# PEER phase (phase_c): start-up order on the tensor engine between the sub-key transposes, the first row transposes and the routing of the first block

A Trainium2 kernel in raw Bass, reviewed for correctness before it was run.

## The reference

~~~python
import jax, jax.numpy as jnp
from jax import lax
import numpy as np
D_MODEL = 1024
BATCH = 1
SEQ = 1024
DEPTH = 1
DEC_BATCH = 1
DEC_SEQ = 64
PAST_LEN = 128
CHUNK = 64
D_MIX = D_MODEL
D_ATTN = D_MIX // 2
D_CONV = D_MIX - D_ATTN
HEAD_DIM = 64
N_HEADS = D_ATTN // HEAD_DIM
CONV_WIDTH = 31
CONV_STATE = CONV_WIDTH - 1
Q_BLOCK = 128
PEER_HEADS = 8
PEER_NKEYS = 128
PEER_EXPERTS = PEER_NKEYS * PEER_NKEYS
PEER_QDIM = 256
PEER_HALF = PEER_QDIM // 2
PEER_TOPK = 16
PEER_TOK_BLOCK = 128
D_IN_PROJ = 3 * D_ATTN + N_HEADS + 2 * D_CONV
RMS_EPS = 1e-6
LN_EPS = 1e-5
kernel_name = 'hymba_conformer_fox_peer_stream_step'
def rms_norm(x, g):
    xf = x.astype(jnp.float32)
    y = xf * lax.rsqrt(jnp.mean(xf * xf, axis=-1, keepdims=True) + RMS_EPS)
    return (y * g.astype(jnp.float32)).astype(x.dtype)
def layer_norm(x, g, b):
    xf = x.astype(jnp.float32)
    mu = jnp.mean(xf, axis=-1, keepdims=True)
    xc = xf - mu
    var = jnp.mean(xc * xc, axis=-1, keepdims=True)
    y = xc * lax.rsqrt(var + LN_EPS) * g.astype(jnp.float32) + b.astype(jnp.float32)
    return y.astype(x.dtype)
def fox_attention(q, k, v, logf, k_past, v_past, logf_past):
    B, T, H, Dh = q.shape
    P = k_past.shape[1]
    L = P + T
    k_all = jnp.concatenate([k_past, k], axis=1).astype(jnp.float32)
    v_all = jnp.concatenate([v_past, v], axis=1).astype(jnp.float32)
    c_all = jnp.cumsum(jnp.concatenate([logf_past, logf], axis=1).astype(jnp.float32), axis=1)
    c_k = jnp.transpose(c_all, (0, 2, 1))
    key_pos = jnp.arange(L)
    qb = Q_BLOCK if T % Q_BLOCK == 0 else T
    nb = T // qb
    scale = HEAD_DIM ** -0.5
    q_blocks = jnp.transpose((q.astype(jnp.float32) * scale).reshape(B, nb, qb, H, Dh), (1, 0, 2, 3, 4))
    cq_blocks = jnp.transpose(c_all[:, P:].reshape(B, nb, qb, H), (1, 0, 3, 2))
    qpos_blocks = (P + jnp.arange(T)).reshape(nb, qb)
    def one_block(args):
        q_blk, cq, qpos = args
        s = jnp.einsum('bqhd,bkhd->bhqk', q_blk, k_all)
        s = s + cq[..., :, None] - c_k[:, :, None, :]
        s = jnp.where(key_pos[None, None, None, :] <= qpos[None, None, :, None], s, -jnp.inf)
        p = jax.nn.softmax(s, axis=-1)
        return jnp.einsum('bhqk,bkhd->bqhd', p, v_all)
    o = lax.map(one_block, (q_blocks, cq_blocks, qpos_blocks))
    return jnp.transpose(o, (1, 0, 2, 3, 4)).reshape(B, T, H * Dh).astype(q.dtype)
def conv_module(a, gate, conv_past, w_dw, b_dw, ln_g, ln_b):
    u = a * jax.nn.sigmoid(gate)
    u_full = jnp.concatenate([conv_past.astype(u.dtype), u], axis=1)
    y = lax.conv_general_dilated(u_full, w_dw[:, None, :].astype(u.dtype), window_strides=(1,),
                                 padding='VALID', dimension_numbers=('NWC', 'WIO', 'NWC'),
                                 feature_group_count=u.shape[-1])
    y = layer_norm(y + b_dw, ln_g, ln_b)
    return jax.nn.silu(y), u_full[:, -CONV_STATE:]
def peer_ffn(x, w_pq, sub_keys, u_emb, v_emb):
    B, T, D = x.shape
    n = B * T
    pad = (-n) % PEER_TOK_BLOCK
    xt = jnp.pad(x.reshape(n, D), ((0, pad), (0, 0)))
    nb = xt.shape[0] // PEER_TOK_BLOCK
    keys = sub_keys.astype(jnp.float32)
    def block(xb):
        t = xb.shape[0]
        q = (xb @ w_pq).astype(jnp.float32).reshape(t, PEER_HEADS, 2, PEER_HALF)
        s = jnp.einsum('thpd,phkd->thpk', q, keys)
        top_s, top_i = lax.top_k(s, PEER_TOPK)
        cand_s = (top_s[:, :, 0, :, None] + top_s[:, :, 1, None, :]).reshape(t, PEER_HEADS, PEER_TOPK * PEER_TOPK)
        cand_i = (top_i[:, :, 0, :, None] * PEER_NKEYS + top_i[:, :, 1, None, :]).reshape(t, PEER_HEADS, PEER_TOPK * PEER_TOPK)
        best_s, best_j = lax.top_k(cand_s, PEER_TOPK)
        expert = jnp.take_along_axis(cand_i, best_j, axis=-1)
        g = jax.nn.softmax(best_s, axis=-1)
        h = jnp.einsum('td,thkd->thk', xb, u_emb[expert])
        act = (g * jax.nn.gelu(h.astype(jnp.float32), approximate=False)).astype(xb.dtype)
        return jnp.einsum('thk,thkd->td', act, v_emb[expert])
    out = lax.map(block, xt.reshape(nb, PEER_TOK_BLOCK, D))
    return out.reshape(nb * PEER_TOK_BLOCK, D)[:n].reshape(B, T, D)
def hybrid_layer(x, k_past, v_past, logf_past, conv_past, g_mix, w_in, b_f, w_dw, b_dw, ln_g, ln_b,
                 w_out, g_ffn, w_pq, sub_keys, u_emb, v_emb):
    B, T, _ = x.shape
    h = rms_norm(x, g_mix)
    z = h @ w_in
    o1 = D_ATTN; o2 = 2 * D_ATTN; o3 = 3 * D_ATTN; o4 = o3 + N_HEADS; o5 = o4 + D_CONV
    q, k, v, f_logit, a, gate = jnp.split(z, [o1, o2, o3, o4, o5], axis=-1)
    q = q.reshape(B, T, N_HEADS, HEAD_DIM)
    k = k.reshape(B, T, N_HEADS, HEAD_DIM)
    v = v.reshape(B, T, N_HEADS, HEAD_DIM)
    logf = jax.nn.log_sigmoid((f_logit + b_f).astype(jnp.float32))
    attn = fox_attention(q, k, v, logf, k_past, v_past, logf_past)
    conv, conv_state = conv_module(a, gate, conv_past, w_dw, b_dw, ln_g, ln_b)
    x = x + jnp.concatenate([attn, conv], axis=-1) @ w_out
    x = x + peer_ffn(rms_norm(x, g_ffn), w_pq, sub_keys, u_emb, v_emb)
    return x, k, v, logf.astype(x.dtype), conv_state
def setup_inputs(seed: int = 0) -> dict:
    key = jax.random.key(seed)
    ks = jax.random.split(key, 24)
    f32 = jnp.float32
    nrm = lambda i, shape, s: jax.random.normal(ks[i], shape, f32) * s
    return {
        'x_prompt': nrm(0, (BATCH, SEQ, D_MODEL), 1.0),
        'x_sample': nrm(1, (DEC_BATCH, DEC_SEQ, D_MODEL), 1.0),
        'cache_k': nrm(2, (DEPTH, DEC_BATCH, PAST_LEN, N_HEADS, HEAD_DIM), 1.0),
        'cache_v': nrm(3, (DEPTH, DEC_BATCH, PAST_LEN, N_HEADS, HEAD_DIM), 1.0),
        'cache_logf': jax.nn.log_sigmoid(3.0 + nrm(4, (DEPTH, DEC_BATCH, PAST_LEN, N_HEADS), 0.5)),
        'state_conv': nrm(5, (DEPTH, DEC_BATCH, CONV_STATE, D_CONV), 0.5),
        'g_mix': 1.0 + nrm(6, (DEPTH, D_MODEL), 0.01),
        'w_in': nrm(7, (DEPTH, D_MODEL, D_IN_PROJ), D_MODEL ** -0.5),
        'b_f': 3.0 + nrm(8, (DEPTH, N_HEADS), 0.5),
        'w_dw': nrm(9, (DEPTH, CONV_WIDTH, D_CONV), CONV_WIDTH ** -0.5),
        'b_dw': nrm(10, (DEPTH, D_CONV), 0.01),
        'ln_g': 1.0 + nrm(11, (DEPTH, D_CONV), 0.01),
        'ln_b': nrm(12, (DEPTH, D_CONV), 0.01),
        'w_out': nrm(13, (DEPTH, D_MIX, D_MODEL), D_MIX ** -0.5),
        'g_ffn': 1.0 + nrm(14, (DEPTH, D_MODEL), 0.01),
        'w_pq': nrm(15, (DEPTH, D_MODEL, PEER_HEADS * PEER_QDIM), D_MODEL ** -0.5),
        'sub_keys': nrm(16, (DEPTH, 2, PEER_HEADS, PEER_NKEYS, PEER_HALF), PEER_HALF ** -0.5),
        'u_emb': nrm(17, (DEPTH, PEER_EXPERTS, D_MODEL), D_MODEL ** -0.5),
        'v_emb': nrm(18, (DEPTH, PEER_EXPERTS, D_MODEL), PEER_HEADS ** -0.5),
        'g_final': 1.0 + nrm(19, (D_MODEL,), 0.01),
    }
def reference(x_prompt, x_sample, cache_k, cache_v, cache_logf, state_conv, g_mix, w_in, b_f, w_dw, b_dw,
              ln_g, ln_b, w_out, g_ffn, w_pq, sub_keys, u_emb, v_emb, g_final):
    xp, xs = x_prompt, x_sample
    bp = xp.shape[0]
    kp_l, vp_l, fp_l, cp_l, ks_l, vs_l, fs_l, cs_l = [], [], [], [], [], [], [], []
    for l in range(DEPTH):
        w = (g_mix[l], w_in[l], b_f[l], w_dw[l], b_dw[l], ln_g[l], ln_b[l], w_out[l], g_ffn[l],
             w_pq[l], sub_keys[l], u_emb[l], v_emb[l])
        empty_kv = jnp.zeros((bp, 0, N_HEADS, HEAD_DIM), xp.dtype)
        empty_f = jnp.zeros((bp, 0, N_HEADS), jnp.float32)
        zero_conv = jnp.zeros((bp, CONV_STATE, D_CONV), xp.dtype)
        xp, kp, vp, fp, cp = hybrid_layer(xp, empty_kv, empty_kv, empty_f, zero_conv, *w)
        xs, ks_, vs_, fs_, cs_ = hybrid_layer(xs, cache_k[l], cache_v[l], cache_logf[l], state_conv[l], *w)
        kp_l.append(kp); vp_l.append(vp); fp_l.append(fp); cp_l.append(cp)
        ks_l.append(ks_); vs_l.append(vs_); fs_l.append(fs_); cs_l.append(cs_)
    y_prompt = rms_norm(xp, g_final)
    y_sample = rms_norm(xs, g_final)
    return (y_prompt, y_sample,
            jnp.stack(kp_l), jnp.stack(vp_l), jnp.stack(fp_l), jnp.stack(cp_l),
            jnp.stack(ks_l), jnp.stack(vs_l), jnp.stack(fs_l), jnp.stack(cs_l))
_drawn_inputs = setup_inputs
def setup_inputs(seed=0):
    import zlib
    import numpy as np
    out = dict(_drawn_inputs(seed))
    spreads = {}
    factors = {'cache_logf': 178.624,
     'g_mix': 4.077,
     'b_dw': 11.899,
     'ln_g': 25.58,
     'ln_b': 26.133,
     'g_ffn': 17.059,
     'g_final': 181.68,
     'cache_k': 3.908,
     'cache_v': 3.18}
    for name, (base, spread) in spreads.items():
        noise = np.random.default_rng([zlib.crc32(name.encode()), seed]).standard_normal(out[name].shape)
        drawn = base * np.exp(spread * noise) if base else spread * noise
        out[name] = __import__('jax').numpy.asarray(drawn.astype(out[name].dtype))
    for name, factor in factors.items():
        out[name] = (out[name] * factor).astype(out[name].dtype)
    return out
~~~

## The kernel before

This version failed with a data race:

~~~text
PsumBankConflict: PSUM bank conflict (core 0): Activation READ(ps) and the earlier PE WRITE(ps) both use PSUM bank 5, partitions 0-31, and nothing orders them: the earlier instruction is PE instruction #1968 and engine Activation is only synchronized with PE instructions through #1964. Two engines may not access one 2048-byte PSUM bank within the same 32-partition quadrant at the same time, reads included and whether or not their bytes overlap (here partitions 0-127 on PE and 0-127 on Activation): the bank is one single-ported RAM per partition and the hardware does not arbitrate. On trn2 the NEFF runs to completion and NRT reports TRAINIUM_NC_ERROR_TYPE_PSUM_COLLISION (NRT_EXEC_COMPLETED_WITH_ERR, code 1004), a colliding read can return corrupted data and a colliding Activation or DVE write is mostly dropped; measured for every pairing of a PE write, an Activation read or write and a DVE read or write in one block, clean across quadrants and across banks. Order the two with a semaphore wait, or put them on different banks. (neuron-cc's scheduler fences such pairs, in a pass concourse does not run; Tile serializes the accesses to each PSUM bank.)
Prior Instruction I-5927 :  PE Matmult out=[dt.float32@ps_set+2944:[[4096, 128], [1, 128]]] in=[dt.float32@ident_set:[[128, 128], [1, 128]], dt.float32@xn_next_set+384:[[1024, 128], [1, 128]]] start_tensor_calc=True stop_tensor_calc=True is_transpose=True tile_size=(128, 128) tile_position=(0, 0) 
[cut]
~~~

Parts that the change does not touch are left out, as marked.

~~~python
from contextlib import ExitStack
from types import SimpleNamespace
import numpy as np
import concourse.bass as bass
from concourse import mybir
F32 = mybir.dt.float32
U32 = mybir.dt.uint32
ALU = mybir.AluOpType
ACT = mybir.ActivationFunctionType
AX = mybir.AxisListType
P = 128
BANK = 512
MASKED = -1e30
RMS_EPS = 1e-6
LN_EPS = 1e-5
class Chain:
    def __init__(self, eng, sem, base=0, held=None):
        self.eng, self.sem, self.base, self.n, self.held = eng, sem, base, 0, held
    def wait(self, sem, value):
        self.eng.wait_ge(sem, value)
        if self.held is not None:
            self.eng.sem_inc(self.held, 1)
# ... lines 23 to 50 left out
def build(nc, x_prompt, x_sample, cache_k, cache_v, cache_logf, state_conv, g_mix, w_in, b_f, w_dw, b_dw,
# ... lines 52 to 56 left out
    d.x1 = nc.dram_tensor("x1_rows", (s.NB + 1, P, s.D), F32, kind="Internal").ap()
    d.xn2 = nc.dram_tensor("xn2_rows", (s.NB + 1, P, s.D), F32, kind="Internal").ap()
    d.peer = nc.dram_tensor("peer_rows", (s.NB + 1, P, s.D), F32, kind="Internal").ap()
    with ExitStack() as ctx:
        g = SimpleNamespace()
        g.ident = ctx.enter_context(nc.sbuf_tensor("ident", [P, P], F32))
        g.neg_half = ctx.enter_context(nc.sbuf_tensor("neg_half", [P, 1], F32))
        g.ps = ctx.enter_context(nc.psum_tensor("ps", [P, 8, BANK], F32))
# ... lines 65 to 70 left out
def caches(nc, s, ctx):
    c = SimpleNamespace()
    def sb(name, shape):
        return ctx.enter_context(nc.sbuf_tensor(name, shape, F32))
# ... lines 75 to 83 left out
def phase_a(nc, s, d, g, c):
    with ExitStack() as ctx:
        def sb(name, shape):
            return ctx.enter_context(nc.sbuf_tensor(name, shape, F32))
        def sem(name):
            return ctx.enter_context(nc.semaphore(name))
        COLS = {}
# ... lines 91 to 94 left out
        ORDER = ("gate", "a", "f", "q", "k", "v")
        NPROJ = len(ORDER)
        HALO = s.TAPS - 1
# ... lines 98 to 123 left out
        NVEC = s.DCH + 3 * s.CCH
# ... lines 125 to 162 left out
        BLOCKS = s.NB + 1
        HB, GATE, A_, F_, Q_, K_, V_ = 0, 2, 3, 4, 5, 6, 7
        BANK_OF = {"gate": GATE, "a": A_, "f": F_, "q": Q_, "k": K_, "v": V_}
        KTB, UTB = 2, 0
        PAST = 1
# ... lines 168 to 221 left out
        def _(pool):
# ... lines 223 to 236 left out
            SETUP_LINKS = chain.n
            LINKS = 3
# ... lines 239 to 270 left out
        def _(act):
# ... lines 272 to 327 left out
            SETUP_LINKS, LINKS = chain.n, 2
# ... lines 329 to 390 left out
        def _(dve):
# ... lines 392 to 420 left out
            SETUP_LINKS, LINKS = chain.n, s.TAPS * s.CCH + 1
# ... lines 422 to 429 left out
def phase_b(nc, s, d, g, c):
    with ExitStack() as ctx:
        def sb(name, shape):
            return ctx.enter_context(nc.sbuf_tensor(name, shape, F32))
        def sem(name):
            return ctx.enter_context(nc.semaphore(name))
        HALF = s.NB // 2
        SPAN = HALF * P
# ... lines 438 to 480 left out
        H = s.H
        BLOCKS = s.NB + 1
# ... lines 483 to 521 left out
        def _(pool):
# ... lines 523 to 527 left out
            SETUP_LINKS, LINKS = chain.n, 4
# ... lines 529 to 656 left out
        def _(dve):
# ... lines 658 to 660 left out
            LINKS = H + 3
# ... lines 662 to 669 left out
                    nc.vector.tensor_scalar(ntop[:, h:h + 1], top[:, h:h + 1], -1.0, None, ALU.mult).then_inc(top_ready, 1)
                dve.wait_ge(c_staged, b + 1)
                row_max(0)
                row_max(1)
                dve.wait_ge(y_psum, b + 2)
                chain.link(nc.vector.bn_stats(stats[:, :], ps[:, T_, :]))
                dve.sem_inc(dve_held, 1)
                nc.vector.bn_aggr(mv[:, :], stats[:, :]).then_inc(mv_ready, 1)
                dve.wait_ge(mv_ready, b + 1)
                dve.wait_ge(lnr_ready, b + 1)
                nc.vector.tensor_scalar(z[:, :], ps[:, T_, :], mv[:, 0:1], lnr[:, 0:1], ALU.subtract, ALU.mult).then_inc(z_ready, 1)
                for h in range(H):
                    if nkb > HALF:
                        dve.wait_ge(pT_psum, H * b + h + 1)
                        nc.vector.tensor_copy(probsT[:, BANK:nkb * P], ps[:, PT_ + 1, 0:nkb * P - BANK]).then_inc(pTd_ready, 1)
                    if h + 2 < H:
                        row_max(h + 2)
                    if h == 1:
                        dve.wait_ge(sig_ready, b + 1)
                        for i in range(s.CCH):
                            ins = nc.vector.tensor_scalar(yn[:, i, :], ps[:, T_, i * P:(i + 1) * P], c.ln_g[:, i:i + 1],
                                                          c.ln_b[:, i:i + 1], ALU.mult, ALU.add)
                        chain.link(ins)
                        nc.vector.tensor_tensor(out=catT[:, s.CCH:s.DCH, :], in0=yn[:, :, :], in1=sig[:, :, :],
                                                op=ALU.mult).then_inc(conv_ready, 1)
                dve.wait_ge(pv_psum, H * (b + 1))
                chain.link(nc.vector.reciprocal(rinv[:, :], rs[:, :]))
                nc.vector.tensor_tensor(out=o[:, :].rearrange("p (h e) -> p h e", e=s.HD),
                                        in0=ps[:, O_, :].rearrange("p (h e) -> p h e", e=s.HD),
                                        in1=rinv[:, :].unsqueeze(2).broadcast_to([P, H, s.HD]), op=ALU.mult).then_inc(o_ready, 1)
                dve.wait_ge(x1_psum, b + 1)
                dve.wait_ge(x_here, 16 * (b + 1))
                dve.wait_ge(x1_stored, 16 * (b + 1))
                dve.wait_ge(xn_ready, b + 1)
                nc.vector.tensor_tensor(out=x1[:, :], in0=ps[:, X1_:X1_ + 2, :].rearrange("p a n -> p (a n)"), in1=xres[:, :],
                                        op=ALU.add).then_inc(x1_ready, 1)
                dve.wait_ge(x1_ready, b + 2)
                nc.vector.tensor_tensor_reduce(out=sq[:, :], in0=x1[:, :], in1=x1[:, :], scale=1.0, scalar=0.0, op0=ALU.mult,
                                               op1=ALU.add, accum_out=rms[:, 0:1]).then_inc(ss_ready, 1)
                assert chain.n == LINKS
            over_blocks(dve, body)
def phase_c(nc, s, d, g):
    with ExitStack() as ctx:
        def sb(name, shape, dt=F32):
            return ctx.enter_context(nc.sbuf_tensor(name, shape, dt))
        def sem(name):
            return ctx.enter_context(nc.semaphore(name))
        K, PH = s.K, s.PH
        RING = 8
        DIAGS = 4
        AHEAD = 6
        PAIR = 2 * s.HALF
        NEG = -3.0e38
        w_pq = sb("w_pq_sb", [P, s.DCH, PH * PAIR])
        keysT = sb("sub_keysT", [P, 2, PH, s.NKEYS])
        xn_next = sb("xn_next", [P, s.D])
        xn = sb("xn_c", [P, s.D])
        xnT = sb("xnT_c", [P, s.DCH, P])
        u_rows = sb("u_rows", [P, RING, s.D])
        v_rows = sb("v_rows", [P, RING, s.D])
        keys = v_rows[:, 0:2, :].rearrange("p a n -> p (a n)").rearrange("p (x e) -> p x e", e=s.HALF)
        q = sb("q_c", [P, PAIR])
        qT = sb("qT_c", [P, 2, P])
        half_s = sb("half_scores", [P, 2, 2, s.NKEYS])
        left = sb("left_scores", [P, 2, s.NKEYS])
        top = sb("top_scores", [P, 2, K])
        top_i = sb("top_keys", [P, 2, K], U32)
        top_f = sb("top_keys_f", [P, 2, K])
        cand = sb("cand", [P, K, K])
        cand_left = sb("cand_left", [P, K, K])
        best = sb("best", [P, K])
        best_j = sb("best_j", [P, K], U32)
        ij = sb("best_ij", [P, 2, K], U32)
        ij_f = sb("best_ij_f", [P, 2, K])
        hit = sb("hit", [P, 2, K, K])
        key_f = sb("best_key_f", [P, 2, K])
        nbest = sb("neg_best", [P, 1])
        count = sb("count_to_k", [P, K])
        experts = sb("experts", [P, PH, K], U32)
        exps = sb("gate_exps", [P, PH, K])
        expsum = sb("gate_sums", [P, PH])
        gate_inv = sb("gate_inv", [P, 1])
        dots = sb("dots", [P, 2, K])
        gelu = sb("gelu_c", [P, 2, K])
        act_w = sb("act_c", [P, 2, K])
        diag = sb("diag", [P, DIAGS, P])
        zeros = sb("zeros_c", [P, BANK])
        out_rows = sb("out_rows", [P, s.D])
        w_here, keys_here, xn_here = sem("w_here_c"), sem("keys_here"), sem("xn_here")
        consts = sem("consts_c")
        keys_psum, keys_ready = sem("keys_psum"), sem("keys_ready")
        xn_moved, xnT_psum, xnT_ready = sem("xn_moved"), sem("xnT_psum"), sem("xnT_ready")
        q_psum, q_out, qT_psum, qT_out, s_psum, s_out, s_used = (
            sem(n + "_c") for n in ("q_psum", "q_out", "qT_psum", "qT_out", "s_psum", "s_out", "s_used"))
        best_ready, exps_ready, experts_ready = sem("best_ready"), sem("exps_ready"), sem("experts_ready")
        u_here = [sem(f"u_here{i}") for i in range(RING)]
        v_here = [sem(f"v_here{i}") for i in range(RING)]
        u_used, v_used = sem("u_used"), sem("v_used")
        gelu_ready, act_ready, diag_ready = sem("gelu_ready"), sem("act_ready"), sem("diag_ready")
        sum_psum, out_ready, out_stored = sem("sum_psum"), sem("out_ready"), sem("out_stored")
        dve_chain, dve_held, pool_held = sem("dve_chain_c"), sem("dve_held_c"), sem("pool_held_c")
        ps = g.ps
        ACC_, Q_, QT_, S_, XT_ = 0, 2, 3, 4, 5
        USES = K // RING
        U_FREE, V_FREE = RING, RING + K
        def head_pairs(eng, body):
            with eng.Fori(0, PH // 2) as j:
                for parity in range(2):
                    body(j * 2 + parity, parity)
        block = ctx.enter_context(nc.Block())
        @block.sync
        def _(sp):
            sp.dma_start(xn_next[:, :], d.xn2[0]).then_inc(xn_here, 16)
            for p in range(2):
                sp.dma_start(keys[:, p * PH:(p + 1) * PH, :], d.sub_keys[0, p].rearrange("h k e -> k h e")).then_inc(keys_here, 16)
            sp.dma_start(w_pq[:, :, :], d.w_pq[0].rearrange("(c p) n -> p c n", p=P)).then_inc(w_here, 16)
            sp.sem_inc(out_stored, 16)
            xn_rows = d.xn2.rearrange("b p n -> (b p) n")
            out_dram = d.peer.rearrange("b p n -> (b p) n")
            with sp.Fori(0, s.NB) as i:
                sp.wait_ge(xn_moved, i + 1)
                sp.wait_ge(xnT_psum, i + 1)
                sp.dma_start(xn_next[:, :], xn_rows[bass.ds((i + 1) * P, P), :]).then_inc(xn_here, 16)
                sp.wait_ge(out_ready, i + 2)
                sp.dma_start(out_dram[bass.ds(i * P, P), :], out_rows[:, :]).then_inc(out_stored, 16)
            sp.wait_ge(out_ready, s.NB + 2)
            sp.dma_start(d.peer[s.NB, 0:s.TS, :], out_rows[0:s.TS, :]).then_inc(out_stored, 16)
            sp.wait_ge(out_stored, 16 * (s.NB + 2))
        @block.gpsimd
        def _(pool):
            def wait(semaphore, value):
                pool.wait_ge(semaphore, value)
                pool.sem_inc(pool_held, 1)
            nc.gpsimd.memset(zeros[:, :], 0.0).then_inc(consts, 1)
            nc.gpsimd.iota(count[:, :], pattern=[[1, K]], base=0, channel_multiplier=0,
                           allow_small_or_imprecise_dtypes=True).then_inc(consts, 1)
            def gather(table, ring, here, used, free, n, h, rows):
                for k in range(K):
                    wait(used, free - RING + K * n + k + 1)
                    nc.gpsimd.indirect_dma_start(
                        out=ring[0:rows, k % RING, :], out_offset=None, in_=table,
                        in_offset=bass.IndirectOffsetOnAxis(ap=experts[0:rows, h, k:k + 1], axis=0),
                    ).then_inc(here[k % RING], 16)
            def gather_u(n, h, rows):
                wait(experts_ready, n + 1)
                gather(d.u_emb[0], u_rows, u_here, u_used, U_FREE, n, h, rows)
            def gather_v(n, h, rows):
                gather(d.v_emb[0], v_rows, v_here, v_used, V_FREE, n, h, rows)
            gather_u(0, 0, P)
            with pool.Fori(0, s.NB) as i:
                for h in range(PH):
                    gather_u(i * PH + h + 1, (h + 1) % PH, P)
                    gather_v(i * PH + h, h, P)
            for h in range(PH):
                n = s.NB * PH + h
                if h + 1 < PH:
                    gather_u(n + 1, h + 1, s.TS)
                gather_v(n, h, s.TS)
        @block.tensor
        def _(pe):
            pe.wait_ge(keys_here, 32)
            for x in range(2 * PH):
                ins = pe.transpose(ps[:, 2 + x // 4, (x % 4) * P:(x % 4 + 1) * P], keys[:, x, :], g.ident[:, :])
            ins.then_inc(keys_psum, 1)
            def turn_rows(b):
                pe.wait_ge(xn_here, 16 * (b + 1))
                for x in range(s.DCH):
                    ins = pe.transpose(ps[:, XT_ + x // 4, (x % 4) * P:(x % 4 + 1) * P], xn_next[:, x * P:(x + 1) * P], g.ident[:, :])
                ins.then_inc(xnT_psum, 1)
            def query(b, r, h):
                pe.wait_ge(xnT_ready, b + 1)
                for x in range(s.DCH):
                    ins = pe.matmul(ps[:, Q_, 0:PAIR], xnT[:, x, :], w_pq[:, x, bass.ds(h * PAIR, PAIR)],
                                    start=(x == 0), stop=(x == s.DCH - 1))
                ins.then_inc(q_psum, 1)
            def turn_query(r):
                pe.wait_ge(q_out, r + 1)
                for p in range(2):
                    ins = pe.transpose(ps[:, QT_, p * P:(p + 1) * P], q[:, p * P:(p + 1) * P], g.ident[:, :])
                ins.then_inc(qT_psum, 1)
            def score(r, h):
                pe.wait_ge(qT_out, r + 1)
                pe.wait_ge(s_out, r + 1)
                for p in range(2):
                    keys_h = keysT[:, p, bass.ds(h, 1), :].rearrange("p a k -> p (a k)")
                    ins = pe.matmul(ps[:, S_, p * P:(p + 1) * P], qT[:, p, :], keys_h, start=True, stop=True)
                ins.then_inc(s_psum, 1)
            def weigh(n, k, rows):
                pe.wait_ge(v_here[k % RING], 16 * (USES * n + k // RING + 1))
                pe.wait_ge(diag_ready, 2 * K + K * n + k + 1)
                for half in range(s.D // BANK):
                    ins = pe.matmul(ps[0:rows, ACC_ + half, :], diag[0:rows, k % DIAGS, 0:rows],
                                    v_rows[0:rows, k % RING, half * BANK:(half + 1) * BANK], start=False, stop=False)
                ins.then_inc(v_used, 1)
            def sums(rows, first):
                for half in range(s.D // BANK):
                    ins = pe.matmul(ps[0:rows, ACC_ + half, :], zeros[0:rows, 0:rows], zeros[0:rows, 0:BANK],
                                    start=first, stop=not first)
                return ins
            pe.sem_inc(v_used, V_FREE)
            turn_rows(0)
            pe.wait_ge(keys_ready, 1)
            pe.wait_ge(w_here, 16)
            def first_route(h, parity):
                query(0, h, h)
                turn_query(h)
                score(h, h)
            head_pairs(pe, first_route)
            pe.wait_ge(consts, 2)
            with pe.Fori(0, s.NB) as i:
                turn_rows(i + 1)
                pe.wait_ge(out_ready, i + 1)
                sums(P, True)
                def head(h, parity):
                    n = i * PH + h
                    for k in range(K):
                        weigh(n, k, P)
                        if k == 0:
                            query(i + 1, n + PH, h)
                        if k == 3:
                            turn_query(n + PH)
                        if k == 6:
                            score(n + PH, h)
                head_pairs(pe, head)
                sums(P, False).then_inc(sum_psum, 1)
            pe.wait_ge(out_ready, s.NB + 1)
            sums(s.TS, True)
            for h in range(PH):
                for k in range(K):
                    weigh(s.NB * PH + h, k, s.TS)
            sums(s.TS, False).then_inc(sum_psum, 1)
        @block.scalar
        def _(act):
            act.wait_ge(keys_psum, 1)
            for x in range(2 * PH // 4):
                dst = keysT[:, x // 2, 4 * (x % 2):4 * (x % 2) + 4, :]
                ins = nc.scalar.copy(dst, ps[:, 2 + x, :].rearrange("p (h k) -> p h k", k=s.NKEYS))
            ins.then_inc(keys_ready, 1)
            def rows_out(b):
                act.wait_ge(xnT_psum, b + 1)
                for x in range(2):
                    ins = nc.scalar.copy(xnT[:, 4 * x:4 * x + 4, :], ps[:, XT_ + x, :].rearrange("p (c t) -> p c t", t=P))
                ins.then_inc(xnT_ready, 1)
            def query_out(r):
                act.wait_ge(q_psum, r + 1)
                nc.scalar.copy(q[:, :], ps[:, Q_, 0:PAIR]).then_inc(q_out, 1)
            def turned_out(r):
                act.wait_ge(qT_psum, r + 1)
                nc.scalar.copy(qT[:, :, :], ps[:, QT_, 0:PAIR].rearrange("p (a t) -> p a t", t=P)).then_inc(qT_out, 1)
            def scores_out(r, parity):
                act.wait_ge(s_psum, r + 1)
                act.wait_ge(s_used, r + 1)
                nc.scalar.copy(half_s[:, parity, :, :], ps[:, S_, 0:2 * s.NKEYS].rearrange("p (a k) -> p a k", a=2)).then_inc(s_out, 1)
            def gate_exps(r, slot):
                act.wait_ge(best_ready, r + 1)
                nc.scalar.activation(exps[:, bass.ds(slot, 1), :].rearrange("p a k -> p (a k)"), best[:, :], ACT.Exp,
                                     bias=nbest[:, 0:1], accum_out=expsum[:, bass.ds(slot, 1)]).then_inc(exps_ready, 1)
            def gelus(n, parity, rows):
                act.wait_ge(u_used, U_FREE + K * (n + 1))
                act.wait_ge(act_ready, n + 1)
                nc.scalar.activation(gelu[0:rows, parity, :], dots[0:rows, parity, :], ACT.Gelu).then_inc(gelu_ready, 1)
            def diagonals(n, parity, ks, rows):
                for k in ks:
                    act.wait_ge(act_ready, n + 2)
                    act.wait_ge(v_used, V_FREE + K * n + k - DIAGS + 1)
                    nc.scalar.mul(diag[0:rows, k % DIAGS, 0:rows], g.ident[0:rows, 0:rows],
                                  act_w[0:rows, parity, k:k + 1]).then_inc(diag_ready, 1)
            act.sem_inc(s_out, 1)
            act.sem_inc(diag_ready, 2 * K)
            act.sem_inc(out_ready, 1)
            rows_out(0)
            with act.Fori(0, AHEAD // 2) as j:
                for parity in range(2):
                    r = j * 2 + parity
                    query_out(r)
                    turned_out(r)
                    scores_out(r, parity)
                    gate_exps(r, r)
            for r in range(AHEAD, PH):
                query_out(r)
                turned_out(r)
                scores_out(r, r % 2)
            gelus(0, 0, P)
            with act.Fori(0, s.NB) as i:
                rows_out(i + 1)
                def head(h, parity):
                    n = i * PH + h
                    diagonals(n, parity, range(0, 2), P)
                    gate_exps(n + AHEAD, (h + AHEAD) % PH)
                    diagonals(n, parity, range(2, 3), P)
                    query_out(n + PH)
                    diagonals(n, parity, range(3, 6), P)
                    turned_out(n + PH)
                    diagonals(n, parity, range(6, 9), P)
                    scores_out(n + PH, parity)
                    gelus(n + 1, 1 - parity, P)
                    diagonals(n, parity, range(9, K), P)
                head_pairs(act, head)
                act.wait_ge(sum_psum, i + 1)
                act.wait_ge(out_stored, 16 * (i + 1))
                nc.scalar.copy(out_rows[:, :], ps[:, ACC_:ACC_ + 2, :].rearrange("p a n -> p (a n)")).then_inc(out_ready, 1)
            for h in range(PH):
                n = s.NB * PH + h
                diagonals(n, h % 2, range(0, 2), s.TS)
                if h + AHEAD < PH:
                    gate_exps(n + AHEAD, h + AHEAD)
                diagonals(n, h % 2, range(2, 9), s.TS)
                if h + 1 < PH:
                    gelus(n + 1, 1 - h % 2, s.TS)
                diagonals(n, h % 2, range(9, K), s.TS)
            act.wait_ge(sum_psum, s.NB + 1)
            act.wait_ge(out_stored, 16 * (s.NB + 1))
            nc.scalar.copy(out_rows[0:s.TS, :], ps[0:s.TS, ACC_:ACC_ + 2, :].rearrange("p a n -> p (a n)")).then_inc(out_ready, 1)
        @block.vector
        def _(dve):
            chain = Chain(dve, dve_chain)
            def settle(ins):
                chain.link(ins)
                dve.sem_inc(dve_held, 1)
            def choose(r, parity, slot):
                dve.wait_ge(s_out, r + 2)
                dve.sem_inc(dve_held, 1)
                sc = half_s[:, parity, :, :]
                for p in range(2):
                    ins = nc.vector.max(top[:, p, 0:8], sc[:, p, :])
                settle(ins)
                for p in range(2):
                    nc.vector.max_index(top_i[:, p, 0:8], top[:, p, 0:8], sc[:, p, :])
                for p in range(2):
                    ins = nc.vector.match_replace(left[:, p, :], top[:, p, 0:8], sc[:, p, :], NEG)
                ins.then_inc(s_used, 1)
                dve.wait_ge(s_used, 2 + r + 1)
                dve.sem_inc(dve_held, 1)
                for p in range(2):
                    ins = nc.vector.max(top[:, p, 8:K], left[:, p, :])
                settle(ins)
                for p in range(2):
                    ins = nc.vector.max_index(top_i[:, p, 8:K], top[:, p, 8:K], left[:, p, :])
                nc.vector.tensor_tensor(out=cand[:, :, :], in0=top[:, 0, :].unsqueeze(2).broadcast_to([P, K, K]),
                                        in1=top[:, 1, :].unsqueeze(1).broadcast_to([P, K, K]), op=ALU.add).then_inc(dve_chain, 1)
                chain.n += 1
                dve.wait_ge(dve_chain, chain.base + chain.n)
                chain.link(nc.vector.tensor_copy(top_f[:, :, :], top_i[:, :, :]))
                dve.wait_ge(exps_ready, r + 1)
                dve.sem_inc(dve_held, 1)
                flat, flat_left = (t[:, :, :].rearrange("p a b -> p (a b)") for t in (cand, cand_left))
                settle(nc.vector.max(best[:, 0:8], flat))
                nc.vector.max_index(best_j[:, 0:8], best[:, 0:8], flat)
                settle(nc.vector.match_replace(flat_left, best[:, 0:8], flat, NEG))
                settle(nc.vector.max(best[:, 8:K], flat_left))
                settle(nc.vector.max_index(best_j[:, 8:K], best[:, 8:K], flat_left))
                nc.vector.tensor_scalar(nbest[:, :], best[:, 0:1], -1.0, None, ALU.mult).then_inc(best_ready, 1)
                nc.vector.tensor_scalar(ij[:, 0, :], best_j[:, :], 4, None, ALU.logical_shift_right)
                chain.link(nc.vector.tensor_scalar(ij[:, 1, :], best_j[:, :], K - 1, None, ALU.bitwise_and))
                chain.link(nc.vector.tensor_copy(ij_f[:, :, :], ij[:, :, :]))
                chain.link(nc.vector.tensor_tensor(out=hit[:, :, :, :], in0=ij_f[:, :, :].unsqueeze(3).broadcast_to([P, 2, K, K]),
                                                   in1=count[:, :].unsqueeze(1).unsqueeze(1).broadcast_to([P, 2, K, K]), op=ALU.is_equal))
                chain.link(nc.vector.tensor_tensor(out=hit[:, :, :, :], in0=hit[:, :, :, :],
                                                   in1=top_f[:, :, :].unsqueeze(2).broadcast_to([P, 2, K, K]), op=ALU.mult))
                chain.link(nc.vector.tensor_reduce(key_f[:, :, :], hit[:, :, :, :], AX.X, ALU.add))
                nc.vector.scalar_tensor_tensor(out=experts[:, bass.ds(slot, 1), :].rearrange("p a k -> p (a k)"), in0=key_f[:, 0, :],
                                               scalar=float(s.NKEYS), in1=key_f[:, 1, :], op0=ALU.mult,
                                               op1=ALU.add).then_inc(experts_ready, 1)
            def dot(n, parity, rows):
                for k in range(K):
                    dve.wait_ge(u_here[k % RING], 16 * (USES * n + k // RING + 1))
                    row = u_rows[0:rows, k % RING, :]
                    nc.vector.tensor_tensor_reduce(out=row, in0=row, in1=xn[0:rows, :], scale=1.0, scalar=0.0, op0=ALU.mult,
                                                   op1=ALU.add, accum_out=dots[0:rows, parity, k:k + 1]).then_inc(u_used, 1)
            def weights(n, parity, h, rows):
                dve.wait_ge(exps_ready, n + 2)
                chain.link(nc.vector.reciprocal(gate_inv[0:rows, :], expsum[0:rows, bass.ds(h, 1)]))
                dve.wait_ge(gelu_ready, n + 1)
                dve.wait_ge(diag_ready, K * n + K)
                nc.vector.scalar_tensor_tensor(out=act_w[0:rows, parity, :], in0=gelu[0:rows, parity, :], scalar=gate_inv[0:rows, 0:1],
                                               in1=exps[0:rows, bass.ds(h, 1), :].rearrange("p a k -> p (a k)"),
                                               op0=ALU.mult, op1=ALU.mult).then_inc(act_ready, 1)
            def take_rows(b):
                dve.wait_ge(xn_here, 16 * (b + 1))
                dve.wait_ge(u_used, U_FREE + b * PH * K)
                nc.vector.tensor_copy(xn[:, :], xn_next[:, :]).then_inc(xn_moved, 1)
                dve.wait_ge(xn_moved, b + 1)
                dve.sem_inc(dve_held, 1)
            dve.sem_inc(u_used, U_FREE)
            dve.sem_inc(s_used, 2)
            dve.sem_inc(act_ready, 1)
            dve.sem_inc(exps_ready, 1)
            dve.wait_ge(consts, 2)
            CHOOSE = 13
            with dve.Fori(0, AHEAD // 2) as j:
                for parity in range(2):
                    r = j * 2 + parity
                    chain.at(r * CHOOSE)
                    choose(r, parity, r)
                    assert chain.n == CHOOSE, chain.n
            with dve.Fori(0, s.NB) as i:
                take_rows(i)
                def head(h, parity):
                    n = i * PH + h
                    dot(n, parity, P)
                    dve.wait_ge(v_used, V_FREE + K * (n - 1))
                    chain.at(AHEAD * CHOOSE + n * (CHOOSE + 1))
# ... lines 1072 to 1083 left out
def phase_d(nc, s, d, g):
    with ExitStack() as ctx:
        def sb(name, shape):
            return ctx.enter_context(nc.sbuf_tensor(name, shape, F32))
        def sem(name):
            return ctx.enter_context(nc.semaphore(name))
# ... lines 1090 to 1098 left out
        BLOCKS = s.NB + 1
# ... lines 1100 to 1154 left out
INPUTS = ["x_prompt", "x_sample", "cache_k", "cache_v", "cache_logf", "state_conv", "g_mix", "w_in", "b_f", "w_dw",
          "b_dw", "ln_g", "ln_b", "w_out", "g_ffn", "w_pq", "sub_keys", "u_emb", "v_emb", "g_final"]
def kernel(**inputs):
# ... lines 1158 to 1161 left out
    for name in INPUTS:
        a = np.ascontiguousarray(inputs[name])
        arrays["in_" + name] = a
        args.append(nc.dram_tensor("in_" + name, a.shape, mybir.dt.from_np(a.dtype), kind="ExternalInput").ap())
# ... lines 1166 to 1171 left out
    for i, shape in enumerate(outs):
        args.append(nc.dram_tensor(f"out_{i}", shape, F32, kind="ExternalOutput").ap())
# ... lines 1174 to 1177 left out
~~~

## The change

Phase C routes each token block to its PEER experts while the previous block's expert rows are gathered and summed. At the start, the tensor engine transposes the sub-keys into PSUM and ScalarE copies them to SBUF. The tensor engine then transposes the first block's normalised rows and begins the queries. The edit makes the tensor engine wait for the sub-key copies before it issues the row transposes, because the two steps share a PSUM bank.

~~~diff
--- before.py
+++ after.py
@@ -866,10 +866,10 @@
                     ins = pe.matmul(ps[0:rows, ACC_ + half, :], zeros[0:rows, 0:rows], zeros[0:rows, 0:BANK],
                                     start=first, stop=not first)
                 return ins
             pe.sem_inc(v_used, V_FREE)
+            pe.wait_ge(keys_ready, 1)
             turn_rows(0)
-            pe.wait_ge(keys_ready, 1)
             pe.wait_ge(w_here, 16)
             def first_route(h, parity):
                 query(0, h, h)
                 turn_query(h)
~~~

## The check

The check is the build for the chip, then a run in the instruction-level simulator with its race detector on. The run must end, and the outputs must be finite and agree with the reference within bounds. The ways it can end:

A. it passes
B. a data race: two accesses to the same memory (SBUF, PSUM or DRAM) that nothing orders, a PSUM bank conflict among them
C. a semaphore race: a wait that different increments can meet, or an increment or clear that is not ordered with a wait and can change what the wait sees
D. deadlock or hang: instructions wait on each other for ever, whether the build finds the cycle, the simulator stops, or the run times out
E. NaN or inf turns up in an output or on the way
F. wrong values: finite, but they differ from the reference by more than the check allows
G. a read of memory that was never written or still holds another tile's data, or an access out of bounds
H. the build refuses the kernel: no space, an operand or instruction that the hardware rules do not allow, or a check of the builder such as low-precision accumulation
I. the chip stops the program with an error

## The review, before the run

**Changed lines.** The key transposes write `ps[:, 2 + x // 4, ...]` for x = 0..15, so banks 2 to 5. ScalarE reads those four banks, and only its last copy carries `keys_ready`. `turn_rows(0)` writes `XT_ + x // 4`, so banks 5 and 6.

With `pe.wait_ge(keys_ready, 1)` ahead of it, the bank 5 write follows the bank 5 read. The Trainium skill's PSUM page asks for exactly this ordering per bank and quadrant. No cycle arises: ScalarE reaches `keys_ready` after `keys_psum` alone and waits for `xnT_psum` only later, in `rows_out(0)`.

**Other PSUM banks.**
- Bank 2: `query(r)` follows `turn_query(r-1)`, which waited for `q_out`.
- Bank 3: `turn_query(r)` follows `score(r-1)`, which waited for `qT_out`.
- Bank 4: `score` waits `s_out >= r + 1`. With the initial 1, that means `scores_out(r-1)` is done.
- Banks 5 and 6 in the loop: `turn_rows(i+1)` follows queries that waited `xnT_ready >= i + 1`.
- Banks 0 and 1: `sums(P, True)` waits `out_ready >= i + 1`, and ScalarE reads after `sum_psum`. Each accumulator bank holds one group, so no foreign start clears it.
- VectorE touches no PSUM in this phase.

**SBUF reuse.**
- `keys` aliases `v_rows[:, 0:2, :]`. The first `gather_v` follows `gather_u(1)`, whose `experts_ready >= 2` descends from a `score` issued after the key transposes.
- `xn_next` is reloaded after both `xn_moved` and `xnT_psum`.
- `xnT` is rewritten after `xnT_psum`, which the tensor engine raises after the previous block's queries.
- U ring: gather m waits `u_used >= m + 1`. The initial 8 makes that m-7 dots, so dot m-8 has finished.
- V ring: the wait 24 - 8 + m + 1 gives m-7 weighs. `diag` waits for m-3 weighs with four slots.
- Expert slot (n+6)%8 was last used by n-2. `v_used >= 24 + 16(n-1)` covers all weighs through n-2.
- `act_w`: `diag_ready >= 16n + 16` minus the initial 32 covers the diagonals through n-2.
- `half_s`: `s_used >= r + 1` with the initial 2 means choose(r-2) has finished with it.
- `exps` slots are rewritten only after `act_ready >= n + 2`.

**VectorE chain.** `choose` contains 13 links, matching `CHOOSE`. `weights` adds one, matching `n * (CHOOSE + 1)`. `max_index` results reach `top_f` only after the later `cand` addition has been waited for.

**Semaphores.** Initial credits come from the same engine as later increments, except for `exps_ready` and the DMA-fed `out_stored`. The VectorE credit on `exps_ready` precedes `best_ready`, which ScalarE needs before its first increment. `out_stored` receives its SP credit before any store can be issued. Each ring slot has its own DMA semaphore. Final counts agree: `out_ready` 1+8+1 = 10 and `out_stored` 16·10 = 160.

**Deadlock.** `gather_u(n+1)` needs the first dots of n+1. Those need `weights(n)` and `choose(n+6)`, which rest on ScalarE heads up to n-1. `gelus(n+1)` sits after diagonal 8 of head n, and the weighs it follows need only diagonals already issued. At a block edge, `dot` of the next block needs `take_rows(i+1)`, and SP loaded that block early in iteration i. No cycle was found.

**Sample block.** `gather_u(64, ...)` and `gelus(64, ...)` use 128 rows while the dots cover 64. The remaining `dots` rows hold finite values from head 62. `choose` runs on all rows, so rows 64 to 127 of `xn2[8]` must have been written in phase B.

**Numerics.** The gate exponential subtracts the row maximum. Experts around the top-16 boundary carry little weight after the sharp softmax. No layout error shows in the key order: p = x // 2 and heads 4·(x % 2).

**Least trusted place.** The previous run stopped at the first row transposes, so it does not show the rest of phase C or phase D passing. The unshown VectorE tail and phase D, which must not use the unwritten rows of `peer[NB]`, are the weakest points.

A 0.70, B 0.09, C 0.03, D 0.03, E 0.03, F 0.07, G 0.03, H 0.01, I 0.01

Forecast: A

## The result

The version passed the check.

## Why

The earlier run decides the main point. Its report names a PE transpose with output `ps_set+2944` and input `xn_next_set+384`. A row of `ps` is 8 banks of 512, and 2944 = 5·512 + 384, so this is bank 5, columns 384 to 511. The input offset is 3·128. That is `x = 3` of `turn_rows(0)`, where `XT_ + x // 4` is 5.

The report cuts the Activation instruction, but it can be inferred. Activation was synchronized with PE only through #1964, and #1968 is four instructions later, which fits `x` = 0 to 3. `rows_out(0)` waits `xnT_psum`, raised after all eight row transposes, so it would have been ordered. What remains is the last key copy, reading `ps[:, 2 + x, :]` with `x = 3`, under `act.wait_ge(keys_psum, 1)` alone.

**What orders it now.** The sixteen key transposes fill banks 2 to 5. ScalarE copies them in order and the last copy, the one that reads bank 5, carries `ins.then_inc(keys_ready, 1)`. PE now runs `pe.wait_ge(keys_ready, 1)` before `turn_rows(0)`. In the old order nothing held PE back: `pe.wait_ge(xn_here, 16 * (b + 1))` waits for a load, not for a bank. The row transposes could then overwrite the keys of `p = 1`, heads 4 to 7, before they were copied.

**Why the move makes no cycle.** In PE's code the key transposes and `keys_psum` come before the wait. In ScalarE's code `keys_ready` comes before `rows_out(0)`. So ScalarE can raise `keys_ready` without the row transposes.

**Banks 5 and 6 later.** `turn_rows(i + 1)` rewrites them after queries of block i, which passed `pe.wait_ge(xnT_ready, b + 1)`, so `rows_out(i)` had finished. Without that wait, `query` could read `xnT` before `rows_out` wrote it; the bank order would still follow from `turn_query`'s wait on `q_out`, which ScalarE raises after `rows_out` in its own order (not run).

**Banks 2 to 4.** `query(r)` follows `turn_query(r - 1)`, which waited `q_out >= r`. `turn_query(r)` follows `score(r - 1)`, which waited `qT_out >= r`. `score(r)` waits `s_out >= r + 1`, one of which is the initial credit, so `scores_out(r - 1)` is done. A credit of 2 would loosen this wait by one round; bank 4 would still be ordered, because `score(r)` also waits `qT_out >= r + 1` and ScalarE runs `turned_out(r)` after `scores_out(r - 1)`, but `choose(r)`, which waits `s_out >= r + 2`, could then read `half_s` before `scores_out(r)` wrote it (not run).

**Banks 0 and 1.** `pe.wait_ge(out_ready, i + 1)` counts one credit and i output copies before `sums(P, True)` starts a new group. ScalarE reads after `sum_psum`. Only one group is open per bank, so its start flag clears no other group's bits.

**The key buffer.** `keys` is a view of `v_rows[:, 0:2, :]`. The credit `pe.sem_inc(v_used, V_FREE)` does not prove that the key transposes have finished. The protection is `wait(experts_ready, n + 1)` in `gather_u`, which precedes `gather_v` and descends through `choose` from a `score` behind those transposes.

**Rings.** For gather m in the V ring the wait is 17 + m against a credit of 24, so m − 7 weighs are done, including m − 8, the slot's last user. A credit one higher with the gather's wait unchanged could let a gather overwrite a row still to be read (not run); raising `V_FREE` itself shifts both sides and changes nothing here.

The pass covers the rest on these inputs, including the VectorE tail and phase D, whose lines are left out. No run leaves out any other wait, so the evidence does not show which of them are needed or how close the values lie to the bound.

## On a chip

No chip run is shown. The Trainium skill's page on ScalarE measures `exp` up to 165 ULP from exact on silicon, and nothing shown says whether the simulator reproduces that; `gate_exps` takes the scores already selected, so its error cannot turn a near tie there, and whether an `exp` in the earlier phases, whose lines are mostly left out, could do so is open.

## The review in hindsight

The forecast was right. The deciding step was to place both writers in banks, "banks 2 to 5" against "banks 5 and 6", and to see that only the last key copy carries `keys_ready`, so that the wait puts the bank 5 write after the bank 5 read. The second step was the cycle check: ScalarE needs `keys_psum` alone before it raises `keys_ready`, and waits `xnT_psum` only later.

The tracing of the rings, credits and the `keys` alias against `v_rows` holds when the printed waits are counted again. For the alias it rested on `experts_ready` and not on the `v_used` credit, which is the right one to trust.

One sentence is loose: "The previous run stopped at the first row transposes". The report names those transposes as the earlier access; the access reported against them was an Activation read of bank 5. The conclusion drawn from it, that the old run says nothing about the later code, is unaffected.

## What to carry to other kernels

When a set-up step borrows PSUM banks from the main loop, list the banks of both by number and find the wait that puts the last set-up read before the first main-loop write. A wait for input data, such as `xn_here` before `turn_rows(0)`, does not free a bank unless what raises it is ordered after the bank's last read. When a wait is moved earlier, check that its signaller needs nothing that the waiting engine issues after it, and that what raises the signal is ordered after the last read of the shared bank, for example because the signal sits on the last reader or on a later compute instruction of the same engine.
